# A change to a kernel

A Trainium2 kernel in raw Bass. Each change is traced through the code before it is run; then its result is given, and at the end why.

## The inputs

From the reference program:

~~~python
D_MODEL = 2048
BATCH = 1
SEQ = 256
DEPTH = 1
PLE_DIM = 256
D_FF = 5632
EPS = 1e-6
MLA_HEADS = 8
QK_NOPE = 128
QK_ROPE = 64
QK_HEAD = QK_NOPE + QK_ROPE
V_HEAD = 128
Q_LORA = 512
KV_LORA = 256
ROPE_BASE = 10000.0
Q_BLOCK = 128
MLA_OUT = MLA_HEADS * V_HEAD
MLA_IN = Q_LORA + KV_LORA + QK_ROPE
RWKV_HEAD = 64
RWKV_HEADS = 16
RWKV_DIM = RWKV_HEADS * RWKV_HEAD
DECAY_LORA = 64
AAA_LORA = 64
GATE_LORA = 128
GN_EPS = 64e-5
RWKV_IN = 3 * RWKV_DIM + DECAY_LORA + AAA_LORA + GATE_LORA
D_MIX = MLA_OUT + RWKV_DIM
D_IN = MLA_IN + RWKV_IN
kernel_name = "hymba_mla_rwkv7_macaron_ple"
~~~

The reference program's inputs, by name, type and shape:

~~~text
x: float32 [1, 256, 2048]
p: float32 [1, 1, 256, 256]
norm_ffn1: float32 [1, 2048]
w1_gate: float32 [1, 2048, 5632]
w1_up: float32 [1, 2048, 5632]
w1_down: float32 [1, 5632, 2048]
norm_mix: float32 [1, 2048]
w_in: float32 [1, 2048, 4160]
q_a_norm: float32 [1, 512]
w_q_b: float32 [1, 512, 1536]
kv_a_norm: float32 [1, 256]
w_kv_b: float32 [1, 256, 2048]
q_norm: float32 [1, 192]
k_norm: float32 [1, 192]
mu_shift: float32 [1, 3328]
w0: float32 [1, 1024]
w_w2: float32 [1, 64, 1024]
a0: float32 [1, 1024]
w_a2: float32 [1, 64, 1024]
w_g2: float32 [1, 128, 1024]
k_k: float32 [1, 1024]
k_a: float32 [1, 1024]
r_k: float32 [1, 16, 64]
ln_x_w: float32 [1, 1024]
ln_x_b: float32 [1, 1024]
w_out: float32 [1, 2048, 2048]
norm_ffn2: float32 [1, 2048]
w2_gate: float32 [1, 2048, 5632]
w2_up: float32 [1, 2048, 5632]
w2_down: float32 [1, 5632, 2048]
norm_ple: float32 [1, 2048]
w_ple_gate: float32 [1, 2048, 2048]
w_ple_proj: float32 [1, 256, 2048]
~~~

## The kernel

This version passes the check below. Parts that the changes do not touch are left out, as marked.

~~~python
from contextlib import ExitStack
import numpy as np
import concourse.bass as bass
from concourse import mybir
F32 = mybir.dt.float32
F32R = mybir.dt.float32r
U32 = mybir.dt.uint32
ALU = mybir.AluOpType
ACT = mybir.ActivationFunctionType
X_AXIS = mybir.AxisListType.X
P = 128
SEQ, D, FF, PLE = 256, 2048, 5632, 256
TT = SEQ // P
# ... lines 14 to 17 left out
Q_LORA, KV_LORA = 512, 256
MLA_IN = Q_LORA + KV_LORA + ROPE
RH, RN = 16, 64
# ... lines 21 to 24 left out
EPS, GN_EPS = 1e-6, 64e-5
CHUNK = 64
NCHUNK = SEQ // CHUNK
# ... lines 28 to 41 left out
PROJ = FFN2 + FFN_BLOCKS
GATE = PROJ + 2
BLOCKS = GATE + 16
def block_width(n):
    if WIN <= n < QB:
# ... lines 47 to 53 stand in the diff
    rate = -np.exp(-0.5)
    parts = {
        "ident": s == t,
        "cum_in": rate * (same & (s <= t)),
        "cum_ex": rate * (same & (s < t)),
        "cum_all": rate * ((s // CHUNK) == np.arange(2)[None, :]),
        "mask_b": np.concatenate([-1.0 * (same & (s < t)), same & (s <= t)], 1),
        "mask_k": np.concatenate([same & (s < t), same & (s <= t)], 1),
        "mask_bt": -1.0 * (same & (s > t)),
        "two_heads": (s // RN) == (t // RN),
# ... lines 64 to 80 left out
def hybrid_layer(nc, table, w, out, DEBUG=None):
    where = constant_table()[1]
    ctx = ExitStack()
    with ctx:
# ... lines 85 to 104 left out
        HT = base[0]
# ... lines 106 to 114 left out
        def const(name):
            a, n = where[name]
            return con[:, a:a + n]
# ... lines 118 to 160 left out
        alpha = sb("alpha", [P, TT, 256])
        B_ = sb("B_", [P, TT, 256])
        Kd = sb("Kd", [P, TT, 256])
        R_ = sb("R_", [P, TT, 256])
        vv = sb("vv", [P, TT, 256])
        gg = sb("gg", [P, TT, 256])
        bonus = sb("bonus", [P, TT, 256])
        lnc = sb("lnc", [P, 2, 256])
# ... lines 169 to 171 left out
        X = sb("X", [P, 8, P], at=HT)
        Q = sb("Q", [P, 8, P], at=HT + 4096)
        XT = sb("XT", [P, 8, P])
        AB = sb("AB", [P, 8, 256])
        AK = sb("AK", [P, 8, 256])
        FT = sb("FT", [P, 8, P])
        PCM = sb("PCM", [P, NCHUNK, 2, P])
# ... lines 179 to 181 left out
        U = sb("U", [P, TT, 256])
        S = sb("S", [P, 2, P])
        oo = sb("oo", [P, TT, 256])
        tmp = sb("tmp", [P, TT, 256])
        hsg = sb("hsg", [P, 2, 8])
        wl3 = sb("wl3", [P, 3, 256])
        hsf = sb("hsf", [P, 2, 8])
        pc = sb("pc", [P, 2, NCHUNK])
        base[0] = WHI0
        zz = sb("zz", [P, TT, 3, 256])
        pv3 = sb("pv3", [P, TT, 3, 256])
        gc = sb("gc", [P, 6, 256])
        aa = sb("aa", [P, TT, 256])
        sigw = sb("sigw", [P, TT, 256])
        ggn = sb("ggn", [P, TT, 256])
# ... lines 197 to 203 left out
        bon = sb("bon", [P, TT, 256])
        assert base[0] <= WHI0 + 4 * BLK * (WHI + WLO)
        z_dram = nc.dram_tensor("z_scratch", [SEQ + 1, RWKV_IN], F32, kind="Internal").ap()
        PS = ctx.enter_context(nc.psum_tensor("PS", [P, 8, COLS], F32))
        ident = const("ident")
        def sem(name):
            return ctx.enter_context(nc.semaphore(name))
        ident_loaded, gains_loaded, x_loaded, con_loaded = map(sem, ("ident_loaded", "gains_loaded", "x_loaded", "con_loaded"))
        raw_loaded = [sem(f"raw_loaded{k}") for k in range(RAW)]
        hi_ready, lo_ready, block_used = map(sem, ("hi_ready", "lo_ready", "block_used"))
        gains_turned, banks_read = sem("gains_turned"), sem("banks_read")
        xT_turned, xT_hi_ready, xT_ready = map(sem, ("xT_turned", "xT_hi_ready", "xT_ready"))
        squares, var_ready, rstd_ready = sem("squares"), sem("var_ready"), sem("rstd_ready")
# ... lines 217 to 223 stand in the diff
        lora_mixed, lora_curved, lora_turned, lora_ready = map(sem, ("lora_mixed", "lora_curved", "lora_turned", "lora_ready"))
        lat_squares, lat_turned, lat_hi, lat_ready = map(sem, ("lat_squares", "lat_turned", "lat_hi", "lat_ready"))
        q_evac, kv_evac, q_squares, q_summed, k_squares = map(sem, ("q_evac", "kv_evac", "q_squares", "q_summed", "k_squares"))
        qkn_ready, v4_ready, qk_turned, qT_ready, kT_ready = map(sem, ("qkn_ready", "v4_ready", "qk_turned", "qT_ready", "kT_ready"))
        scored, neg_max, exps, probs_ready, probs_turned = map(sem, ("scored", "neg_max", "exps", "probs_ready", "probs_turned"))
        PT_a, PT_v, attended, head_hi, heads_out = map(sem, ("PT_a", "PT_v", "attended", "head_hi", "heads_out"))
# ... lines 230 to 236 stand in the diff
        y_done, y_ready, w1_done, w1_ready, w2_done, w2_ready = map(
            sem, ("y_done", "y_ready", "w1_done", "w1_ready", "w2_done", "w2_ready"))
        ws_done, u_ready, rs_copied, ds_done, s_ready, ou_done, ou_read = map(
            sem, ("ws_done", "u_ready", "rs_copied", "ds_done", "s_ready", "ou_done", "ou_read"))
        o_ready, o_turned = sem("o_ready"), sem("o_turned")
        proj_evac, p_loaded, p_turned, p_hi, p_ready, gate_ready, y_added, stored = map(
            sem, ("proj_evac", "p_loaded", "p_turned", "p_hi", "p_ready", "gate_ready", "y_added", "stored"))
# ... lines 244 to 247 left out
        def load_block(sp, n, src, it=0):
            kt, c = src.shape[1], src.shape[2]
            if n >= RAW:
                sp.wait_ge(lo_ready, n - RAW + 1 + 12 * it)
            sp.dma_start(raw[:, n % RAW, 0:kt * c].rearrange("p (k c) -> p k c", k=kt), src).then_inc(
                raw_loaded[n % RAW], 16)
        def split_hi(act, n, it=0):
# ... lines 255 to 261 left out
        def split_lo(dve, n, it=0):
# ... lines 263 to 270 left out
        def products(pe, n, hi, lo, kts, banks, cols, first, last, it=0):
            pe.wait_ge(lo_ready, n + 1 + 12 * it)
            wd = cols * len(banks)
            for j, kt in enumerate(kts):
                for t in range(TT):
                    for g in range(len(banks)):
                        acc = PS[:, banks[g][t], 0:cols]
# ... lines 278 to 315 left out
        def h_turn(pe, f, i, it=0):
# ... lines 317 to 323 left out
        def down(pe, f, n, i, it=0):
# ... lines 325 to 346 left out
        def silu(act, f, B, it=0):
# ... lines 348 to 351 left out
        def hT_part_hi(act, f, i, it=0):
# ... lines 353 to 370 left out
        def hidden(dve, f, n, i, it=0):
# ... lines 372 to 377 left out
        def hT_part_lo(dve, f, i, it=0):
# ... lines 379 to 382 left out
        def update_x(dve, n, j, factor, it=0):
# ... lines 384 to 445 left out
        def z_out(act, ci):
# ... lines 447 to 450 left out
            for t in range(TT):
                dst = zl[:, t, :] if ci == 0 else zm[:, t, 0:cols] if ci == 1 else zm[:, t, Q_LORA:MLA_IN] if ci == 2 \
# ... lines 453 to 455 left out
        def act_w_in(act):
            act.wait_ge(rstd_ready, 2)
            for s in range(4 * NCH):
# ... lines 459 to 472 left out
                if s == 25:
                    act.wait_ge(lat_turned, 1)
                    for kt in range(6):
                        dst = hT_hi[:, kt, :] if kt < 4 else kvT_hi[:, kt - 4, :]
# ... lines 477 to 512 left out
        def link(dve, ins, per=0, it=0):
# ... lines 514 to 583 left out
        def pe_mla(pe):
            with pe.Fori(0, HEADS // 4) as it:
# ... lines 586 to 601 left out
                for hh in range(4):
                    acc = PS[:, 2 + hh // 2, (hh % 2) * SEQ:(hh % 2 + 1) * SEQ]
# ... lines 604 to 606 left out
                for k in range(3):
                    pe.wait_ge(probs_ready, 2 * it + (1 if k == 0 else 2))
                    for hh in range(4):
                        src = sc0[:, hh, :] if k == 0 else sc1[:, hh, (k - 1) * P:k * P]
# ... lines 611 to 642 left out
        def dve_mla(dve):
            first, per = links[0], MLA_LINKS
            q4 = q[:, :, :].rearrange("p t (h d) -> p t h d", h=HEADS)
            kv4 = kv[:, :, :].rearrange("p t (h d) -> p t h d", h=HEADS)
            with dve.Fori(0, HEADS // 4) as it:
                def chain(ins):
                    link(dve, ins, per, it)
# ... lines 650 to 659 left out
                for i, (sc, n) in enumerate(((sc0, P), (sc1, SEQ))):
                    dve.wait_ge(scored, 2 * it + i + 1)
                    src = PS[:, 0, :].rearrange("p (h k) -> p h k", h=4) if i == 0 else \
# ... lines 663 to 680 left out
        GROUPS = RH // 4
        def pool_aux(pool):
# ... lines 683 to 695 left out
            pool.dma_start(mul[:, :], w["mu_shift"][3 * RD:].unsqueeze(0).broadcast_to([P, LORA])).then_inc(lora_loaded, 16)
            pool.dma_start(gqk[:, 0, :], w["q_norm"].unsqueeze(0).broadcast_to([P, QK])).then_inc(gqk_loaded, 16)
            pool.dma_start(gqk[:, 1, :], w["k_norm"].unsqueeze(0).broadcast_to([P, QK])).then_inc(gqk_loaded, 16)
# ... lines 699 to 702 left out
                pool.wait_ge(z_evac, ci + 1)
                c = (ci - 3) * COLS
                pool.dma_start(z_dram[1:SEQ + 1, c:c + COLS].rearrange("(t p) c -> p t c", p=P), zst[:, ci % 2, :, :]).then_inc(
                    z_stored[ci % 2], 16)
# ... lines 707 to 723 stand in the diff
                c = bass.ds(256 * r + k * RD, 256)
                sp.dma_start(zz[:, :, k, :], z_dram[1:SEQ + 1, c].rearrange("(t p) c -> p t c", p=P)).then_inc(group_loaded, 16)
                sp.dma_start(pv3[:, :, k, :], z_dram[0:SEQ, c].rearrange("(t p) c -> p t c", p=P)).then_inc(group_loaded, 16)
                sp.dma_start(gc[:, k, :], w["mu_shift"][c].unsqueeze(0).broadcast_to([P, 256])).then_inc(group_loaded, 16)
            for k, name in enumerate(("k_k", "k_a", "r_k")):
                v = w[name] if name != "r_k" else w[name].rearrange("h n -> (h n)")
                sp.dma_start(gc[:, 3 + k, :], v[cols].unsqueeze(0).broadcast_to([P, 256])).then_inc(group_loaded, 16)
            for k, (m, b) in enumerate((("w_w2", "w0"), ("w_a2", "a0"))):
                sp.dma_start(wl3[0:64, k, :], w[m][:, cols]).then_inc(group_loaded, 16)
                sp.dma_start(wl3[64:65, k, :], w[b][cols].unsqueeze(0)).then_inc(group_loaded, 16)
            sp.dma_start(wl3[:, 2, :], w["w_g2"][:, cols]).then_inc(group_loaded, 16)
        def norm_loads(sp, r):
            for k, name in enumerate(("ln_x_w", "ln_x_b")):
                sp.dma_start(lnc[:, k, :], w[name][bass.ds(256 * r, 256)].unsqueeze(0).broadcast_to([P, 256])).then_inc(norm_loaded, 16)
        def sp_rwkv(sp):
            sp.wait_ge(z_stored[0], 48)
            sp.wait_ge(z_stored[1], 48)
            sp.wait_ge(heads_out, 2)
# ... lines 742 to 754 stand in the diff
            return a.rearrange("p s (b two l) -> p s b two l", two=2, l=l)[:, :, :, 0, :]
        HALF_BANKS = ((6, 4, 5), (7, 2, 3))
        def pe_gates(pe, r, part):
            if part == 0:
                pe.wait_ge(heads_out, 1 + r) if not isinstance(r, int) or r else pe.wait_ge(heads_out, 2)
                pe.wait_ge(group_loaded, LOADS * r + LOADS)
                for k in range(2):
                    for t in range(TT):
                        ins = nc.tensor.matmul(PS[:, k, t * 256:(t + 1) * 256], lora_t[0:65, k, t * P:(t + 1) * P],
                                               wl3[0:65, k, :], start=True, stop=True)
            elif part == 1:
                pe.wait_ge(gates_ready, 2 * r + 2)
                for t in range(TT):
                    nc.tensor.matmul(PS[:, 0, t * 256:(t + 1) * 256], lora_t[:, 2, t * P:(t + 1) * P], wl3[:, 2, :],
                                     start=True, stop=True)
                    ins = nc.tensor.matmul(PS[:, 1, t * 256:(t + 1) * 256], const("cum_in"), sigw[:, t, :], start=True, stop=True)
            else:
                pe.wait_ge(exps_ready, 5 * r + 3)
                for t in range(TT):
                    nc.tensor.matmul(PS[:, 0, t * 256:(t + 1) * 256], const("cum_ex"), sigw[:, t, :], start=True, stop=True)
                    for pr in range(2):
                        ins = nc.tensor.matmul(PS[:, 1, pr * 4 + 2 * t:pr * 4 + 2 * t + 2], sigw[:, t, pr * P:(pr + 1) * P],
                                               const("cum_all"), start=True, stop=True)
            ins.then_inc(lora_out, 1)
        def systems(lo=0, hi=8):
            return [(s, s // 4, (s // 2) % 2, s % 2) for s in range(lo, hi)]
        def pe_scores(pe, r):
            for k, src in enumerate((alpha, B_, Kd, R_)):
# ... lines 783 to 785 left out
                for pr in range(2):
                    for t in range(TT):
                        ins = nc.tensor.transpose(PS[:, k, (2 * pr + t) * P:(2 * pr + t + 1) * P],
                                                  src[:, t, pr * P:(pr + 1) * P], ident)
                ins.then_inc(turned, 1)
            pe.wait_ge(AR_a, 3 * r + 3)
            pe.wait_ge(AR_v, 3 * r + 3)
            if not isinstance(r, int):
                pe.wait_ge(ou_read, r)
            for s, t, pr, par in systems():
                ins = nc.tensor.matmul(PS[:, 4 + s // 2, (s % 2) * 256:(s % 2 + 1) * 256], BTm[:, par, pr, t * P:(t + 1) * P],
                                       ART[:, pr, t, :, :], start=True, stop=True)
                if s % 2:
                    ins.then_inc(ab_done, 1)
            for s, t, pr, par in systems():
                ins = nc.tensor.matmul(PS[:, s // 2, (s % 2) * 256:(s % 2 + 1) * 256], KTm[:, par, pr, t * P:(t + 1) * P],
                                       ART[:, pr, t, :, :], start=True, stop=True)
                if s % 2:
                    ins.then_inc(ak_done, 1)
            for s, t, pr, par in systems():
                if s % 4 == 0:
                    pe.wait_ge(ab_ready, 4 * r + s // 4 + 1)
                ins = nc.tensor.matmul(PS[:, 4 + s // 4, (s % 4) * P:(s % 4 + 1) * P], ART[:, pr, t, 0, :],
# ... lines 809 to 835 stand in the diff
            for s, t, pr, par in systems():
                ins = nc.tensor.matmul(PS[:, 3 * t, (s % 4) * P:(s % 4 + 1) * P], AK[:, s, 0:P], vv[:, t, pr * P:(pr + 1) * P],
                                       start=True, stop=True)
            ins.then_inc(y_done, 1)
            pe.wait_ge(inv_ready, 20 * r + 20)
            for s, t, pr, par in systems():
                ins = nc.tensor.matmul(PS[:, 1 + t, (s % 4) * P:(s % 4 + 1) * P], alpha[:, t, pr * P:(pr + 1) * P], X[:, s, :],
                                       start=True, stop=True)
            ins.then_inc(w1_done, 1)
            pe.wait_ge(y_ready, 2 * r + 2)
            for s, t, pr, par in systems():
                ins = nc.tensor.matmul(PS[:, 6 + t, (s % 4) * P:(s % 4 + 1) * P], X[:, s, :], Y[:, 2 * (s // 2):2 * (s // 2) + 2, :],
                                       start=True, stop=True)
            ins.then_inc(w2_done, 1)
            pe.wait_ge(w1_ready, r + 1)
            for c in range(NCHUNK):
                t, rows = c // 2, slice((c % 2) * CHUNK, (c % 2 + 1) * CHUNK)
                pe.wait_ge(s_ready, 4 * r + c + 1)
                for pr in range(2):
                    ins = nc.tensor.matmul(PS[:, 4, pr * P:(pr + 1) * P], W1T[:, pr, t, :], S[:, pr, :], start=True, stop=True)
                ins.then_inc(ws_done, 1)
                if c:
                    pe.wait_ge(rs_copied, 4 * r + c)
# ... lines 859 to 882 stand in the diff
            ins.then_inc(o_turned, 1)
        def pe_rwkv(pe):
# ... lines 885 to 896 stand in the diff
            return a.rearrange("p (t c) -> p t c", t=TT)
        def act_gates(act, r, part):
            act.wait_ge(lora_out, 3 * r + part + 1)
            if part == 0:
                for k, dst in enumerate((sigw, aa)):
                    nc.scalar.activation(dst[:, :, :], tiles(PS[:, k, :]), ACT.Sigmoid).then_inc(gates_ready, 1)
            elif part == 1:
                nc.scalar.activation(ggn[:, :, :], tiles(PS[:, 0, :]), ACT.Copy).then_inc(exps_ready, 1)
                nc.scalar.activation(pinv[:, :, :], tiles(PS[:, 1, :]), ACT.Exp, scale=-1.0).then_inc(exps_ready, 1)
                nc.scalar.activation(pin[:, :, :], tiles(PS[:, 1, :]), ACT.Exp).then_inc(exps_ready, 1)
            else:
# ... lines 908 to 913 stand in the diff
            for par in range(2):
                rows = slice(par * RN, (par + 1) * RN)
# ... lines 916 to 935 stand in the diff
            act.wait_ge(y_done, r + 1)
            for t in range(TT):
                yt = Y[:, 4 * t:4 * t + 4, :].rearrange("p (a b) c -> p a b c", b=2)
                for par in range(2):
                    ins = nc.scalar.activation(yt[:, :, par, :], own_half(PS[:, 3 * t, :], par), ACT.Copy)
                ins.then_inc(y_ready, 1)
            act.wait_ge(w2_done, r + 1)
            for t in range(TT):
                wt = W2[:, t, :].rearrange("p (a b c) -> p a b c", a=2, b=2)
                for par in range(2):
                    ins = nc.scalar.activation(wt[:, :, par, :], own_half(PS[:, 6 + t, :], par), ACT.Copy)
                ins.then_inc(w2_ready, 1)
            for c in range(NCHUNK):
                rows = slice((c % 2) * CHUNK, (c % 2 + 1) * CHUNK)
                act.wait_ge(ws_done, 8 * r + 2 * c + 2)
                nc.scalar.activation(oo[rows, c // 2, :], PS[rows, 5, 0:256], ACT.Copy).then_inc(rs_copied, 1)
        def act_out(act, r):
            act.wait_ge(o_turned, r + 1)
            nc.scalar.activation(xT_hi[:, bass.ds(2 * r + HEADS, 2), :], PS[:, 0, :].rearrange("p (a s) -> p a s", a=2),
                                 ACT.Copy).then_inc(head_hi, 1)
        def act_rwkv(act):
# ... lines 957 to 977 stand in the diff
            def chain(ins):
                link(dve, ins, *loop)
            def tt(o, a, b, op):
# ... lines 981 to 1040 stand in the diff
                                    const("mask_bt").unsqueeze(1).broadcast_to([P, 4, P]), ALU.mult).then_inc(ft_ready, 1)
                dve.wait_ge(xinit, 2 * r + 2)
                dve.wait_ge(ft_ready, 2 * r + 2)
                dve.wait_ge(ab_ready, 4 * r + 4)
# ... lines 1045 to 1054 stand in the diff
                            if not (k and last):
# ... lines 1056 to 1063 stand in the diff
                for par in range(2):
                    rows = slice(par * RN, (par + 1) * RN)
                    src = PS[rows, 1:3, :].rearrange("p t (a q c) -> p a t q c", a=2, q=2)[:, :, :, par, :]
                    ins = v.tensor_copy(W1T[rows, :, :, :], src)
                    if par:
                        ins.then_inc(w1_ready, 1)
                    else:
                        chain(ins)
                dve.wait_ge(w2_ready, 2 * r + 2)
                for c in range(NCHUNK):
                    rows = slice((c % 2) * CHUNK, (c % 2 + 1) * CHUNK)
                    dve.wait_ge(ws_done, 8 * r + 2 * c + 1)
# ... lines 1076 to 1111 stand in the diff
                                f32(xT_hi[:, bass.ds(2 * r + HEADS, 2), :]), ALU.subtract).then_inc(heads_out, 1)
            v.memset(BTm[:, :, :, :], 0.0)
            v.memset(KTm[:, :, :, :], 0.0)
            chain(v.memset(Q[:, :, :], 0.0))
# ... lines 1116 to 1139 stand in the diff
        @block.sync
        def _(sp):
            sp.dma_start(ident, table[:, 0:P]).then_inc(ident_loaded, 16)
            for k, (name, n) in enumerate((("norm_ffn1", 16), ("norm_mix", 16), ("norm_ffn2", 16), ("norm_ple", 16),
                                           ("q_a_norm", 4), ("kv_a_norm", 2))):
# ... lines 1145 to 1148 left out
            def ffn_loads(B, g, u, d):
# ... lines 1150 to 1152 left out
                def downs(n, rows, it=0):
                    for j in range(4):
                        load_block(sp, n + j, w[d].rearrange("(k p) n -> p k n", p=P)[:, rows, j * COLS:(j + 1) * COLS], it)
                up_or_gate(g, B, slice(0, COLS))
                up_or_gate(u, B + 4, slice(0, COLS))
# ... lines 1158 to 1188 left out
        def _(pool):
# ... lines 1190 to 1197 left out
        def _(pe):
# ... lines 1199 to 1238 left out
        def _(act):
# ... lines 1240 to 1289 left out
        def _(dve):
# ... lines 1291 to 1353 left out
~~~

## The check

Each version is built for the chip and then run in the instruction-level simulator with its race detector on. The run must end, and the outputs must be finite and agree with the reference within bounds. A version can fail by a data race, a semaphore race, a deadlock, NaN or inf, wrong values, a read of memory that it has not written, or a refusal by the build. The simulator fills memory that was never written with NaN and refuses most reads of bytes that still belong to an earlier tile. The race detector takes semaphore waits and drains, with what follows from them, as order. Queue order serves between TensorE's matmuls and transposes, except in the row-tile case below; on another engine it does not order a compute instruction's write after an earlier compute instruction's read, whatever the distance. It also counts as data races, when nothing orders them, two engines on one PSUM bank and 32-partition quadrant, reads included; two matmuls from different row tiles of one tiling mode into one bank and quadrant; and two Pool instructions in which different Q7 cores both read or both write the same 16 partitions, the cores being counted from each operand's start partition. A wait on an engine's compute instruction covers its earlier compute instructions. Most reads of SBUF or PSUM bytes last written under another tensor's name are refused, padding included.

## Change 1, to the kernel above

~~~diff
--- before.py
+++ after.py
@@ -47,7 +47,7 @@
         return 4 * WIN_CHUNKS[(n - WIN) // 4][1]
     return BLK
 LEVELS = (1, 2, 4, 8, 16, 32)
-MLA_LINKS, RWKV_LINKS = 7, 28
+MLA_LINKS, RWKV_LINKS, POOL_LINKS = 7, 17, 6
 def constant_table():
     s, t = np.arange(P)[:, None], np.arange(P)[None, :]
     same = (s // CHUNK) == (t // CHUNK)
@@ -217,7 +217,7 @@
         qk_var, qk_rstd = sem("qk_var"), sem("qk_rstd")
         silu_ready, h_ready, h_turned, hT_hi_ready, hT_ready = map(
             sem, ("silu_ready", "h_ready", "h_turned", "hT_hi_ready", "hT_ready"))
-        vec, act_chain, zero_row = sem("vec"), sem("act_chain"), sem("zero_row")
+        vec, pool_chain, zero_row = sem("vec"), sem("pool_chain"), sem("zero_row")
         z_evac, lora_stored, zero_stored = sem("z_evac"), sem("lora_stored"), sem("zero_stored")
         z_stored = [sem(f"z_stored{k}") for k in range(2)]
         lora_loaded, gqk_loaded = sem("lora_loaded"), sem("gqk_loaded")
@@ -230,7 +230,9 @@
         group_loaded, norm_loaded, lora_out, gates_ready, exps_ready = map(
             sem, ("group_loaded", "norm_loaded", "lora_out", "gates_ready", "exps_ready"))
         kk_var, kk_pow, out_var, out_pow = map(sem, ("kk_var", "kk_pow", "out_var", "out_pow"))
-        front_ready, handed, turned, AR_a, AR_v = map(sem, ("front_ready", "handed", "turned", "AR_a", "AR_v"))
+        front_ready, v_handed, handed, turned, AR_a, AR_v = map(
+            sem, ("front_ready", "v_handed", "handed", "turned", "AR_a", "AR_v"))
+        shift_ready, PCM_ready, out_centred = sem("shift_ready"), sem("PCM_ready"), sem("out_centred")
         ab_done, ak_done, ft_done, ab_ready, ak_ready, ft_ready = map(
             sem, ("ab_done", "ak_done", "ft_done", "ab_ready", "ak_ready", "ft_ready"))
         xinit, inv_q, inv_qs, inv_x, inv_ready = map(sem, ("xinit", "inv_q", "inv_qs", "inv_x", "inv_ready"))
@@ -707,17 +709,58 @@
             for k in range(2):
                 pool.wait_ge(qk_var, k + 1)
                 power(ssq[:, k, :, :].rearrange("p t h -> p (t h)"), "minus_half", qk_rstd)
-            def kk_norm(r):
+            pool_rwkv(pool)
+        bonus_ready = sem("bonus_ready")
+        def bc_t(a):
+            return a.unsqueeze(1).broadcast_to([P, TT, 256])
+        def by_head(a):
+            return a.rearrange("p t (h n) -> p (t h) n", n=RN)
+        def per_head(a):
+            return a.unsqueeze(2).broadcast_to([P, 8, RN])
+        def pool_rwkv(pool):
+            g = nc.gpsimd
+            steps = [0, 0, 0]
+            def tt(o, a, b, op):
+                steps[0] += 1
+                g.tensor_tensor(o, a, b, op).then_inc(pool_chain, 1)
+                pool.wait_ge(pool_chain, steps[0] + steps[1] * steps[2] if steps[1] else steps[0])
+            def shift(r):
+                pool.wait_ge(group_loaded, LOADS * r + LOADS)
+                tt(pv3[:, :, :, :], pv3[:, :, :, :], zz[:, :, :, :], ALU.subtract)
+                tt(pv3[:, :, :, :], pv3[:, :, :, :], gc[:, 0:3, :].unsqueeze(1).broadcast_to([P, TT, 3, 256]), ALU.mult)
+                g.tensor_tensor(zz[:, :, :, :], zz[:, :, :, :], pv3[:, :, :, :], ALU.add).then_inc(shift_ready, 1)
                 pool.wait_ge(kk_var, r + 1)
                 power(hsf[:, 0, :], "half", kk_pow)
-            def out_factor(r):
+            def chunk_decay(r):
+                pool.wait_ge(exps_ready, 5 * r + 5)
+                g.tensor_tensor(PCM[:, :, :, :], const("two_heads").unsqueeze(1).unsqueeze(1).broadcast_to([P, NCHUNK, 2, P]),
+                                pc[:, :, :].rearrange("p a c -> p c a").unsqueeze(3).broadcast_to([P, NCHUNK, 2, P]),
+                                ALU.mult).then_inc(PCM_ready, 1)
+            def finish(r):
+                o_ = oo[:, :, :]
                 pool.wait_ge(out_var, r + 1)
                 power(hsg[:, 1, :], "minus_half", out_pow)
-            kk_norm(0)
+                pool.wait_ge(out_pow, r + 1)
+                pool.wait_ge(norm_loaded, 32 * r + 32)
+                tt(by_head(o_), by_head(o_), per_head(hsg[:, 1, :]), ALU.mult)
+                tt(o_, o_, bc_t(lnc[:, 0, :]), ALU.mult)
+                tt(o_, o_, bc_t(lnc[:, 1, :]), ALU.add)
+                tt(o_, o_, bonus[:, :, :], ALU.add)
+                g.tensor_tensor(o_, o_, gg[:, :, :], ALU.mult).then_inc(o_ready, 1)
+            shift(0)
+            chunk_decay(0)
+            first = steps[0]
             with pool.Fori(0, GROUPS - 1) as it:
-                kk_norm(it + 1)
-                out_factor(it)
-            out_factor(GROUPS - 1)
+                steps[1:] = [POOL_LINKS, it]
+                shift(it + 1)
+                pool.wait_ge(s_ready, 4 * it + 4)
+                chunk_decay(it + 1)
+                pool.wait_ge(handed, 2 * it + 2)
+                finish(it)
+            assert steps[0] - first == POOL_LINKS, steps[0] - first
+            steps[:] = [first + POOL_LINKS * (GROUPS - 1), 0, 0]
+            pool.wait_ge(handed, 2 * GROUPS)
+            finish(GROUPS - 1)
         def rwkv_loads(sp, r):
             cols = bass.ds(256 * r, 256)
             for k in range(3):
@@ -742,13 +785,14 @@
             rwkv_loads(sp, 0)
             norm_loads(sp, 0)
             with sp.Fori(0, GROUPS - 1) as it:
-                sp.wait_ge(handed, 3 * it + 3)
+                sp.wait_ge(v_handed, it + 1)
                 sp.wait_ge(front_ready, 4 * it + 4)
                 rwkv_loads(sp, it + 1)
                 sp.wait_ge(heads_out, 3 + it)
                 norm_loads(sp, it + 1)
         LOADS = 16 * (9 + 3 + 4 + 1)
         INV = LEVELS[1:]
+        EARLY, LATER = (0, 1), (2, 3, 4)
         def odd_cols(a, l):
             return a.rearrange("p s (b two l) -> p s b two l", two=2, l=l)[:, :, :, 1, :]
         def even_cols(a, l):
@@ -809,27 +853,32 @@
                                        BTm[:, par, pr, t * P:(t + 1) * P], start=True, stop=True)
                 if s % 4 == 3:
                     ins.then_inc(ft_done, 1)
-        def pe_inverse(pe, r, nxt):
-            for n, l in enumerate(INV):
+        def pe_inverse(pe, r, levels, nxt):
+            for n in levels:
                 for h in range(2):
                     pe.wait_ge(inv_ready, 20 * r + (2 if n == 0 else 4 * n + 2 * h))
                     for s, *_ in systems(4 * h, 4 * h + 4):
                         ins = nc.tensor.matmul(PS[:, HALF_BANKS[h][0], (s % 4) * P:(s % 4 + 1) * P], FT[:, s, :], X[:, s, :],
                                                start=True, stop=True)
                     ins.then_inc(inv_q, 1)
-                if nxt is not None and 1 <= n <= 3:
-                    pe_gates(pe, nxt, n - 1)
+                if nxt is not None and n in LATER:
+                    pe_gates(pe, nxt, n - LATER[0])
                 for h in range(2):
                     pe.wait_ge(inv_qs, 10 * r + 2 * n + h + 1)
                     for s, *_ in systems(4 * h, 4 * h + 4):
                         ins = nc.tensor.matmul(PS[:, HALF_BANKS[h][1], (s % 4) * P:(s % 4 + 1) * P], XT[:, s, :], Q[:, s, :],
                                                start=True, stop=True)
                     ins.then_inc(inv_x, 1)
-                    if l != INV[-1]:
+                    if n < len(INV) - 1:
                         for s, *_ in systems(4 * h, 4 * h + 4):
                             ins = nc.tensor.matmul(PS[:, HALF_BANKS[h][2], (s % 4) * P:(s % 4 + 1) * P], Q[:, s, :], XT[:, s, :],
                                                    start=True, stop=True)
                         ins.then_inc(inv_x, 1)
+        def own_tokens(pe, t):
+            for s, _, pr, par in systems(4 * t, 4 * t + 4):
+                ins = nc.tensor.matmul(PS[:, 6 + t, (s % 4) * P:(s % 4 + 1) * P], AB[:, s, P:256], U[:, t, pr * P:(pr + 1) * P],
+                                       start=False, stop=True)
+            ins.then_inc(ou_done, 1)
         def pe_state(pe, r):
             pe.wait_ge(ak_ready, 4 * r + 4)
             pe.wait_ge(handed, 3 * r + 3)
@@ -859,24 +908,27 @@
                 for pr in range(2):
                     ins = nc.tensor.matmul(PS[:, 5, pr * P:(pr + 1) * P], ART[:, pr, t, 1, :], S[:, pr, :], start=True, stop=True)
                 ins.then_inc(ws_done, 1)
-                pe.wait_ge(u_ready, 4 * r + c + 1)
                 if c < NCHUNK - 1:
-                    if c == 0:
-                        pe.wait_ge(w2_ready, 2 * r + 2)
                     for pr in range(2):
                         cc = slice(pr * P, (pr + 1) * P)
-                        nc.tensor.matmul(PS[:, 6, cc], B_[rows, t, cc], U[rows, t, cc], start=True, stop=False)
-                        ins = nc.tensor.matmul(PS[:, 6, cc], Kd[rows, t, cc], vv[rows, t, cc], start=False, stop=True)
+                        nc.tensor.matmul(PS[:, 0, cc], ident, S[:, pr, :], start=True, stop=False)
+                        nc.tensor.matmul(PS[:, 0, cc], Kd[rows, t, cc], vv[rows, t, cc], start=False, stop=False)
+                    pe.wait_ge(u_ready, 4 * r + c + 1)
+                    for pr in range(2):
+                        cc = slice(pr * P, (pr + 1) * P)
+                        ins = nc.tensor.matmul(PS[:, 0, cc], B_[rows, t, cc], U[rows, t, cc], start=False, stop=True)
                     ins.then_inc(ds_done, 1)
-            pe.wait_ge(s_ready, 4 * r + 4)
-            for s, t, pr, par in systems():
-                acc, cc = PS[:, 6 + t, (s % 4) * P:(s % 4 + 1) * P], slice(pr * P, (pr + 1) * P)
-                nc.tensor.matmul(acc, AB[:, s, P:256], U[:, t, cc], start=True, stop=False)
-                ins = nc.tensor.matmul(acc, AK[:, s, P:256], vv[:, t, cc], start=False, stop=True)
-            ins.then_inc(ou_done, 1)
+                if c < 2:
+                    pe.wait_ge(w2_ready, 2 * r + c + 1)
+                    for s, t_, pr, par in systems(4 * c, 4 * c + 4):
+                        nc.tensor.matmul(PS[:, 6 + c, (s % 4) * P:(s % 4 + 1) * P], AK[:, s, P:256],
+                                         vv[:, c, pr * P:(pr + 1) * P], start=True, stop=False)
+                if c == 2:
+                    own_tokens(pe, 0)
+            pe.wait_ge(u_ready, 4 * r + 4)
+            own_tokens(pe, 1)
         def pe_out(pe, r):
             pe.wait_ge(o_ready, r + 1)
-            pe.wait_ge(ak_ready, 4 * r + 8) if not isinstance(r, int) else None
             for pr in range(2):
                 for t in range(TT):
                     ins = nc.tensor.transpose(PS[:, 0, (2 * pr + t) * P:(2 * pr + t + 1) * P], oo[:, t, pr * P:(pr + 1) * P], ident)
@@ -885,12 +937,14 @@
             for part in range(3):
                 pe_gates(pe, 0, part)
             pe_scores(pe, 0)
+            pe_inverse(pe, 0, EARLY, None)
             with pe.Fori(0, GROUPS - 1) as it:
-                pe_inverse(pe, it, it + 1)
+                pe_inverse(pe, it, LATER, it + 1)
                 pe_state(pe, it)
                 pe_scores(pe, it + 1)
+                pe_inverse(pe, it + 1, EARLY, None)
                 pe_out(pe, it)
-            pe_inverse(pe, GROUPS - 1, None)
+            pe_inverse(pe, GROUPS - 1, LATER, None)
             pe_state(pe, GROUPS - 1)
             pe_out(pe, GROUPS - 1)
         def tiles(a):
@@ -908,6 +962,10 @@
                 nc.scalar.activation(pex[:, :, :], tiles(PS[:, 0, :]), ACT.Exp).then_inc(exps_ready, 1)
                 nc.scalar.activation(pc[:, :, :], PS[:, 1, 0:8].rearrange("p (a c) -> p a c", a=2), ACT.Exp).then_inc(exps_ready, 1)
         def act_scores(act, r, before):
+            if before is not None:
+                act.wait_ge(ou_done, 2 * before + 2)
+            act.wait_ge(bonus_ready, r + 1)
+            nc.scalar.activation(vv[:, :, :], zz[:, :, 2, :], ACT.Copy).then_inc(v_handed, 1)
             act.wait_ge(turned, 4 * r + 1)
             nc.scalar.activation(ART[:, :, :, 0, :], PS[:, 0, :].rearrange("p (a t c) -> p a t c", a=2, t=TT), ACT.Copy).then_inc(AR_a, 1)
             act.wait_ge(turned, 4 * r + 2)
@@ -916,20 +974,21 @@
                 nc.scalar.activation(BTm[rows, par, :, :], PS[rows, 1, :].rearrange("p (a c) -> p a c", a=2), ACT.Copy).then_inc(AR_a, 1)
             for dst in (X, XT):
                 nc.scalar.activation(dst[:, :, :], ident.unsqueeze(1).broadcast_to([P, 8, P]), ACT.Copy).then_inc(xinit, 1)
+        def act_hand_over(act, r, before):
             if before is not None:
                 act.wait_ge(o_ready, before + 1)
-            for dst, src in ((gg, ggn[:, :, :]), (bonus, bon[:, :, :]), (vv, zz[:, :, 2, :])):
-                act.wait_ge(bonus_ready, r + 1)
-                nc.scalar.activation(dst[:, :, :], src, ACT.Copy).then_inc(handed, 1)
-        def act_inverse(act, r, nxt):
-            for n, l in enumerate(INV):
+            for dst, src in ((gg, ggn), (bonus, bon)):
+                nc.scalar.activation(dst[:, :, :], src[:, :, :], ACT.Copy).then_inc(handed, 1)
+        def act_inverse(act, r, levels, nxt):
+            for n in levels:
+                l = INV[n]
                 for h in range(2):
                     act.wait_ge(inv_q, 10 * r + 2 * n + h + 1)
                     nc.scalar.activation(odd_cols(Q[:, 4 * h:4 * h + 4, :], l),
                                          odd_cols(PS[:, HALF_BANKS[h][0], :].rearrange("p (s c) -> p s c", s=4), l),
                                          ACT.Copy).then_inc(inv_qs, 1)
-                if nxt is not None and 1 <= n <= 3:
-                    act_gates(act, nxt, n - 1)
+                if nxt is not None and n in LATER:
+                    act_gates(act, nxt, n - LATER[0])
         def own_half(bank, par):
             return bank.rearrange("p (a b c) -> p a b c", a=2, b=2)[:, :, par, par * RN:(par + 1) * RN]
         def act_state(act, r):
@@ -957,21 +1016,18 @@
             for part in range(3):
                 act_gates(act, 0, part)
             act_scores(act, 0, None)
+            act_hand_over(act, 0, None)
+            act_inverse(act, 0, EARLY, None)
             with act.Fori(0, GROUPS - 1) as it:
-                act_inverse(act, it, it + 1)
+                act_inverse(act, it, LATER, it + 1)
                 act_state(act, it)
                 act_scores(act, it + 1, it)
+                act_inverse(act, it + 1, EARLY, None)
+                act_hand_over(act, it + 1, it)
                 act_out(act, it)
-            act_inverse(act, GROUPS - 1, None)
+            act_inverse(act, GROUPS - 1, LATER, None)
             act_state(act, GROUPS - 1)
             act_out(act, GROUPS - 1)
-        bonus_ready = sem("bonus_ready")
-        def bc_t(a):
-            return a.unsqueeze(1).broadcast_to([P, TT, 256])
-        def by_head(a):
-            return a.rearrange("p t (h n) -> p (t h) n", n=RN)
-        def per_head(a):
-            return a.unsqueeze(2).broadcast_to([P, 8, RN])
         def dve_rwkv(dve):
             v = nc.vector
             loop = [0, 0]
@@ -981,60 +1037,51 @@
                 chain(v.tensor_tensor(o, a, b, op))
             def front(r, step):
                 r_, k_, v_ = zz[:, :, 0, :], zz[:, :, 1, :], zz[:, :, 2, :]
-                if step == 0:
-                    dve.wait_ge(group_loaded, LOADS * r + LOADS)
-                    tt(pv3[:, :, :, :], pv3[:, :, :, :], zz[:, :, :, :], ALU.subtract)
-                elif step == 1:
-                    tt(pv3[:, :, :, :], pv3[:, :, :, :], gc[:, 0:3, :].unsqueeze(1).broadcast_to([P, TT, 3, 256]), ALU.mult)
-                elif step == 2:
-                    tt(zz[:, :, :, :], zz[:, :, :, :], pv3[:, :, :, :], ALU.add)
-                elif step == 3:
+                if step == 1:
+                    dve.wait_ge(shift_ready, r + 1)
                     tt(kk[:, :, :], k_, bc_t(gc[:, 3, :]), ALU.mult)
                     tt(tmn[:, :, :], kk[:, :, :], kk[:, :, :], ALU.mult)
                     v.reduce_sum(hsf[:, 0, :], by_head(tmn[:, :, :]), axis=X_AXIS).then_inc(kk_var, 1)
-                elif step == 4:
+                elif step == 2:
                     dve.wait_ge(kk_pow, r + 1)
                     chain(v.tensor_scalar(hsf[:, 0, :], hsf[:, 0, :], 1e-12, None, ALU.max))
                     chain(v.reciprocal(hsf[:, 0, :], hsf[:, 0, :]))
                     tt(by_head(kk[:, :, :]), by_head(kk[:, :, :]), per_head(hsf[:, 0, :]), ALU.mult)
-                elif step == 5:
+                elif step == 3:
                     dve.wait_ge(gates_ready, 2 * r + 2)
                     chain(v.scalar_tensor_tensor(tmn[:, :, :], aa[:, :, :], -1.0, bc_t(gc[:, 4, :]), ALU.add, ALU.mult))
                     chain(v.scalar_tensor_tensor(k2[:, :, :], tmn[:, :, :], 1.0, k_, ALU.add, ALU.mult))
                     tt(bb[:, :, :], kk[:, :, :], aa[:, :, :], ALU.mult)
-                elif step == 6:
+                elif step == 4:
                     tt(tmn[:, :, :], r_, k2[:, :, :], ALU.mult)
                     tt(tmn[:, :, :], tmn[:, :, :], bc_t(gc[:, 5, :]), ALU.mult)
-                elif step == 7:
+                elif step == 5:
                     chain(v.reduce_sum(hsf[:, 1, :], by_head(tmn[:, :, :]), axis=X_AXIS))
                     v.tensor_tensor(bon[:, :, :].rearrange("p t (h n) -> p t h n", n=RN), v_.rearrange("p t (h n) -> p t h n", n=RN),
                                     hsf[:, 1, :].rearrange("p (t h) -> p t h", t=TT).unsqueeze(3).broadcast_to([P, TT, 4, RN]),
                                     ALU.mult).then_inc(bonus_ready, 1)
-            STEPS = 8
+            STEPS = 6
             def with_decay(r):
                 dve.wait_ge(exps_ready, 5 * r + 5)
                 for o, a, b in ((alpha, pex, kk), (B_, bb, pinv), (Kd, pinv, k2)):
                     v.tensor_tensor(o[:, :, :], a[:, :, :], b[:, :, :], ALU.mult).then_inc(front_ready, 1)
                 v.tensor_tensor(R_[:, :, :], pin[:, :, :], zz[:, :, 0, :], ALU.mult).then_inc(front_ready, 1)
-                tt(PCM[:, :, :, :], const("two_heads").unsqueeze(1).unsqueeze(1).broadcast_to([P, NCHUNK, 2, P]),
-                   pc[:, :, :].rearrange("p a c -> p c a").unsqueeze(3).broadcast_to([P, NCHUNK, 2, P]), ALU.mult)
             def joins(l, k, n):
                 return const(f"join{l}")[:, 64 * k:64 * k + 64].rearrange("p (b l) -> p b l", l=l).unsqueeze(1).broadcast_to(
                     [P, n, 64 // l, l]).bitcast(U32)
-            def scores(r, before):
+            def scores(r):
                 dve.wait_ge(turned, 4 * r + 3)
                 for par in range(2):
                     rows = slice(par * RN, (par + 1) * RN)
                     v.tensor_copy(KTm[rows, par, :, :], PS[rows, 2, :].rearrange("p (a c) -> p a c", a=2)).then_inc(AR_v, 1)
                 dve.wait_ge(turned, 4 * r + 4)
                 v.tensor_copy(ART[:, :, :, 1, :], PS[:, 3, :].rearrange("p (a t c) -> p a t c", a=2, t=TT)).then_inc(AR_v, 1)
-                for dst, mask, done, ready, b0 in ((AB, "mask_b", ab_done, ab_ready, 4), (AK, "mask_k", ak_done, ak_ready, 0)):
+                def masked(dst, mask, done, ready, b0):
                     for g in range(4):
                         dve.wait_ge(done, 4 * r + g + 1)
                         v.tensor_tensor(dst[:, 2 * g:2 * g + 2, :], PS[:, b0 + g, :].rearrange("p (s c) -> p s c", s=2),
                                         const(mask).unsqueeze(1).broadcast_to([P, 2, 256]), ALU.mult).then_inc(ready, 1)
-                    if before is not None:
-                        out_norm(before, 0 if dst is AB else 1)
+                masked(AB, "mask_b", ab_done, ab_ready, 4)
                 for g in range(2):
                     dve.wait_ge(ft_done, 2 * r + g + 1)
                     v.tensor_tensor(FT[:, 4 * g:4 * g + 4, :], PS[:, 4 + g, :].rearrange("p (s c) -> p s c", s=4),
@@ -1045,10 +1092,11 @@
                 v.memset(gate_step[:, 2:3], 0.0)
                 v.copy_predicated(odd_cols(X[:, :, :], 1), joins(1, 0, 8), odd_cols(AB[:, :, 0:P], 1)).then_inc(inv_ready, 1)
                 v.copy_predicated(even_cols(XT[:, :, :], 1), joins(1, 1, 8), even_cols(FT[:, :, :], 1)).then_inc(inv_ready, 1)
-            def inverse(r, nxt):
-                for n, l in enumerate(INV):
+                masked(AK, "mask_k", ak_done, ak_ready, 0)
+            def inverse(r, levels, nxt, before):
+                for n in levels:
+                    l, last = INV[n], n == len(INV) - 1
                     for h in range(2):
-                        last = l == INV[-1]
                         dve.wait_ge(inv_x, 18 * r + 4 * n + (h + 1 if last else 2 * h + 2))
                         v.memset(gate_step[:, h:h + 1], 0.0)
                         for k, (dst, cols_) in enumerate(((X, odd_cols), (XT, even_cols))):
@@ -1056,8 +1104,10 @@
                                 src = PS[:, HALF_BANKS[h][1 + k], :].rearrange("p (s c) -> p s c", s=4)
                                 v.copy_predicated(cols_(dst[:, 4 * h:4 * h + 4, :], l), joins(l, k, 4),
                                                   cols_(src, l)).then_inc(inv_ready, 1)
-                        if nxt is not None and 2 * n + h < STEPS:
-                            front(nxt, 2 * n + h)
+                        if nxt is not None:
+                            front(nxt, 2 * (n - LATER[0]) + h)
+                        if before is not None and (n, h) == (0, 0):
+                            out_centre(before)
             def state(r):
                 v.memset(S[:, :, :], 0.0).then_inc(s_ready, 1)
                 dve.wait_ge(w1_done, r + 1)
@@ -1076,36 +1126,28 @@
                     v.scalar_tensor_tensor(U[rows, c // 2, :], PS[rows, 4, 0:256], -1.0, W2[rows, c // 2, :],
                                            ALU.mult, ALU.subtract).then_inc(u_ready, 1)
                     if c < NCHUNK - 1:
+                        if c == 0:
+                            dve.wait_ge(PCM_ready, r + 1)
                         dve.wait_ge(ds_done, 3 * r + c + 1)
-                        sv = S[:, :, :]
-                        tt(sv, sv, PS[:, 6, 0:256].rearrange("p (a c) -> p a c", a=2), ALU.add)
-                        v.tensor_tensor(sv, sv, PCM[:, c, :, :], ALU.mult).then_inc(s_ready, 1)
+                        v.tensor_tensor(S[:, :, :], PS[:, 0, 0:256].rearrange("p (a c) -> p a c", a=2), PCM[:, c, :, :],
+                                        ALU.mult).then_inc(s_ready, 1)
             def add_inner(r):
-                dve.wait_ge(ou_done, r + 1)
                 dve.wait_ge(rs_copied, 4 * r + 4)
                 for t in range(TT):
+                    dve.wait_ge(ou_done, 2 * r + t + 1)
                     for par in range(2):
                         o = oo[:, t, :].rearrange("p (a b c) -> p a b c", a=2, b=2)[:, :, par, :]
                         ins = v.tensor_tensor(o, o, own_half(PS[:, 6 + t, :], par), ALU.add)
                 ins.then_inc(ou_read, 1)
                 dve.wait_ge(ou_read, r + 1)
-            def out_norm(r, part):
+            def out_centre(r):
                 o_ = oo[:, :, :]
-                if part == 0:
-                    chain(v.reduce_sum(hsg[:, 0, :], by_head(o_), axis=X_AXIS))
-                    chain(v.tensor_scalar(hsg[:, 0, :], hsg[:, 0, :], 1.0 / RN, None, ALU.mult))
-                    tt(by_head(o_), by_head(o_), per_head(hsg[:, 0, :]), ALU.subtract)
-                    tt(tmp[:, :, :], o_, o_, ALU.mult)
-                    chain(v.reduce_sum(hsg[:, 1, :], by_head(tmp[:, :, :]), axis=X_AXIS))
-                    v.tensor_scalar(hsg[:, 1, :], hsg[:, 1, :], 1.0 / RN, GN_EPS, ALU.mult, ALU.add).then_inc(out_var, 1)
-                else:
-                    dve.wait_ge(out_pow, r + 1)
-                    dve.wait_ge(norm_loaded, 32 * r + 32)
-                    tt(by_head(o_), by_head(o_), per_head(hsg[:, 1, :]), ALU.mult)
-                    tt(o_, o_, bc_t(lnc[:, 0, :]), ALU.mult)
-                    tt(o_, o_, bc_t(lnc[:, 1, :]), ALU.add)
-                    tt(o_, o_, bonus[:, :, :], ALU.add)
-                    v.tensor_tensor(o_, o_, gg[:, :, :], ALU.mult).then_inc(o_ready, 1)
+                chain(v.reduce_sum(hsg[:, 0, :], by_head(o_), axis=X_AXIS))
+                chain(v.tensor_scalar(hsg[:, 0, :], hsg[:, 0, :], 1.0 / RN, None, ALU.mult))
+                tt(by_head(o_), by_head(o_), per_head(hsg[:, 0, :]), ALU.subtract)
+                tt(tmp[:, :, :], o_, o_, ALU.mult)
+                chain(v.reduce_sum(hsg[:, 1, :], by_head(tmp[:, :, :]), axis=X_AXIS))
+                v.tensor_scalar(hsg[:, 1, :], hsg[:, 1, :], 1.0 / RN, GN_EPS, ALU.mult, ALU.add).then_inc(out_var, 1)
             def out_lo(r):
                 dve.wait_ge(head_hi, 3 + r)
                 v.tensor_tensor(xT_lo[:, bass.ds(2 * r + HEADS, 2), :], PS[:, 0, :].rearrange("p (a s) -> p a s", a=2),
@@ -1116,24 +1158,25 @@
             for step in range(STEPS):
                 front(0, step)
             with_decay(0)
-            scores(0, None)
+            scores(0)
+            inverse(0, EARLY, None, None)
             first = links[0]
             with dve.Fori(0, GROUPS - 1) as it:
                 loop[:] = [RWKV_LINKS, it]
-                inverse(it, it + 1)
+                inverse(it, LATER, it + 1, None)
                 state(it)
                 with_decay(it + 1)
                 add_inner(it)
-                scores(it + 1, it)
+                scores(it + 1)
+                inverse(it + 1, EARLY, None, it)
                 out_lo(it)
             assert links[0] - first == RWKV_LINKS, links[0] - first
             links[0] = first + RWKV_LINKS * (GROUPS - 1)
             loop[:] = [0, 0]
-            inverse(GROUPS - 1, None)
+            inverse(GROUPS - 1, LATER, None, None)
             state(GROUPS - 1)
             add_inner(GROUPS - 1)
-            out_norm(GROUPS - 1, 0)
-            out_norm(GROUPS - 1, 1)
+            out_centre(GROUPS - 1)
             out_lo(GROUPS - 1)
         def cols_of(name, c, n, k0, k1):
             return w[name].rearrange("(k p) n -> p k n", p=P)[:, k0:k1, c:c + n]
~~~

### Trace

1. Hunks in order.
   - Constants: `RWKV_LINKS` 28 to 17, new `POOL_LINKS` 6.
   - Semaphores: `act_chain` becomes `pool_chain`; `v_handed`, `shift_ready`, `PCM_ready`, `out_centred` are new.
   - Pool: takes the token shift (`pv3`, `zz`), `PCM` and the end of the output norm (`oo`). `bonus_ready` and the helpers move up.
   - SP: waits on `v_handed` instead of `handed`. `EARLY` and `LATER` are added.
   - PE: `pe_inverse` takes levels. `own_tokens` uses banks 6 and 7. `pe_state` builds the new state in bank 0. `pe_out` drops its `ak_ready` wait. Early levels move ahead of `pe_out`.
   - ACT: `vv` is copied in `act_scores`; `gg` and `bonus` are copied in `act_hand_over`.
   - DVE: `front` has six steps. The AK mask moves behind the first `inv_ready` pair. The state update is one op. `out_centre` stands inside the early inverse.

2. Link counts. DVE body: `front` steps 1 to 5 give 2+3+3+2+1 = 11, `state` gives 1 for W1T, `out_centre` gives 5; the sum is 17. Pool body: `shift` 2, `finish` 4; the sum is 6. Both asserts hold. Prologue Pool count is 2, so trip 0 waits 3 to 8 and trip 1 waits 9 to 14, matching `steps[0] + steps[1] * steps[2]`.

3. Names. `power` is now called inside `pool_rwkv`, outside `pool_aux`. Its definition stands in left-out lines, so its scope cannot be settled. Remaining uses of `act_chain` in left-out lines cannot be settled either. `bonus_ready` is bound before the block bodies run.

4. Token shift. Does DVE read `zz` before Pool has written it? Pool ends with `.then_inc(shift_ready, 1)` and DVE opens step 1 with `dve.wait_ge(shift_ready, r + 1)`. That closes it. Each Pool `tt` waits on its own increment, so the in-place chain is ordered. All Pool operands are SBUF, which is legal; the Trainium skill says GpSimd cannot touch PSUM.

5. `vv` in group 0: `act.wait_ge(bonus_ready, r + 1)` orders the copy after the shift. In trip `it`, `act.wait_ge(ou_done, 2 * before + 2)` orders it after the last PE use of the old `vv`. `ou_done` rises twice per group, once per `own_tokens`, so trip 0 needs 2 and gets 2. Closed.

6. Scores to the early inverse, group 0. PE's AB products fill banks 4 to 7 and its AK products fill banks 0 to 3 (`PS[:, s // 2, ...]`); FT products reuse 4 and 5. DVE then runs `masked(AB...)`, reads FT from banks 4 and 5, makes the two `copy_predicated` writes, each `.then_inc(inv_ready, 1)`, and only after them `masked(AK, "mask_k", ak_done, ak_ready, 0)`, which reads banks 0, 1, 2, 3.
   PE passes `pe.wait_ge(inv_ready, 20 * r + (2 if n == 0 ...))` at value 2, before any of these AK reads is guaranteed.

7. Which banks does level n = 0 write? `HALF_BANKS = ((6, 4, 5), (7, 2, 3))`. The Q products go to 6 and 7, last read by `masked(AB)`, ahead of `inv_ready` 2: ordered. Half 0 then writes 4 and 5, whose FT reads also precede `inv_ready` 2: ordered. Half 1 writes bank 2 (`XT` times `Q`) and bank 3 (`Q` times `XT`).
   Does something hold half 1 until AK groups 2 and 3 have been read? The only further wait is `pe.wait_ge(inv_qs, 10 * r + 2 * n + h + 1)`, values 1 and 2. ACT raises `inv_qs` after `act.wait_ge(inv_q, ...)`, which PE itself raised. Neither chain passes through `ak_ready`.

8. Could an earlier ACT wait bring in `ak_ready`? In the prologue ACT runs `act_scores(0)`, with waits on `bonus_ready` and `turned`, then `act_hand_over(0)` with no wait, then `act_inverse` with `inv_q`. No. PE's own `ak_ready` wait stands in `pe_state`, later. DVE's `inv_x` wait orders DVE after PE, the wrong direction, and only after the mask.
   So a DVE read of banks 2 and 3 and a PE write to the same banks, all four quadrants, have no order between them. In the old code both masks preceded `inv_ready`, so that wait covered them. The Trainium skill's PSUM page says two engines on one bank and quadrant need a semaphore guard. The suspicion stands: a race in group 0, repeated for every `it + 1`.

9. `handed`. ACT raises it twice per group, for `gg` and `bonus`. The context line in `pe_state` still says `pe.wait_ge(handed, 3 * r + 3)`. For r = 0 it needs 3; after `act_hand_over(0)` the value is 2. The next increment lies in `act_hand_over(1, 0)`, behind `act_state(0)`, which opens with `act.wait_ge(y_done, r + 1)`. PE raises `y_done` only after the `handed` wait. PE and ACT wait on each other for ever at the first `pe_state`. Pool's own target, `2 * it + 2`, agrees with two increments per group, so the PE target is stale.

10. State. Bank 0 held AV for `t = 0` (`3 * t` is 0). ACT reads it before `y_ready`, and PE waits `y_ready` 2 before W2, hence before the bank 0 writes. DVE reads bank 0 for S and raises `s_ready`, which PE awaits before the next chunk. Closed. Between column ranges of bank 0 each group is opened and closed in turn inside the first loop, but the later B_ product uses `start=False` for `pr = 0` after `pr = 1` has issued `start=True`. `pr = 1`'s flag clears the bits of bank 0 on all quadrants, so the B_U product for `pr = 0` would overwrite rather than add, losing S and K'V there. The Trainium skill's PSUM page gives exactly that rule, two open groups in one bank. The same holds in banks 6 and 7, where four column slices take `start=True` before `own_tokens` adds. On the chip these would be wrong values, reached only past step 9.

11. `PCM`: Pool waits `s_ready` 4 * it + 4 before rewriting, after DVE's last read at c = 2. `oo`: Pool waits `out_var`, raised after DVE's chained ops, and `pe_out` waits `o_ready`. Both close.

12. Ranking. The unordered pair of step 8 lies in the prologue, at level 0 of the first inverse, and needs no particular timing, since no wait orders either side. The deadlock of step 9 is equally certain but comes at `pe_state(0)`, after the prologue and the later levels. The accumulation loss of step 10 comes after that. A detector that judges accesses as they are made meets the bank 2 and 3 conflict first; only one that reports at the end would let the hang come first. The forecast is a data race on PSUM banks 2 and 3 between the AK mask and the first inverse.

Verdict before the run: it fails with a data race (chance of passing: 2 in 100).

### Result

The version failed with a data race.

~~~text
PsumBankConflict: PSUM bank conflict (core 0): PE WRITE(PS) and the earlier DVE READ(PS) both use PSUM bank 2, partitions 0-31, and nothing orders them: the earlier instruction is DVE instruction #438 and engine PE is only synchronized with DVE instructions through #435.
Prior Instruction I-6502 : DVE TensorTensor wait:S[ak_done]>=3 out=[dt.float32@AK_113_set+1024:[[2048, 128], [1, 512]]] in=[dt.float32@PS_set+1024:[[4096, 128], [1, 512]], dt.float32@con_57_set+642:[[2308, 128], [0, 2], [1, 256]]] op=AluOpType.mult  update:S[ak_ready]++1
Current Instruction I-2759 :  PE Matmult wait:S[inv_qs]>=2 out=[dt.float32@PS_set+1024:[[4096, 128], [1, 128]]] in=[dt.float32@Q_110_set+512:[[1024, 128], [1, 128]], dt.float32@XT_111_set+512:[[1024, 128], [1, 128]]] start_tensor_calc=True stop_tensor_calc=True tile_size=(128, 128) tile_position=(0, 0) 
~~~

## Trying a fix

Step 8 found it: DVE I-6502 is the AK mask on `ak_done` 3, PE I-2759 the bank 2 product behind `inv_qs` 2. Half 1 needs `ak_ready`. Steps 9 and 10 also hold; level 4 likewise leaves ACT's reads of banks 0 and 1 unordered before `pe_state`.

~~~diff
--- before.py
+++ after.py
@@ -866,4 +866,6 @@
                 for h in range(2):
                     pe.wait_ge(inv_qs, 10 * r + 2 * n + h + 1)
+                    if n == 0 and h == 1:
+                        pe.wait_ge(ak_ready, 4 * r + 4)
                     for s, *_ in systems(4 * h, 4 * h + 4):
                         ins = nc.tensor.matmul(PS[:, HALF_BANKS[h][1], (s % 4) * P:(s % 4 + 1) * P], XT[:, s, :], Q[:, s, :],
@@ -875,12 +877,15 @@
                                                    start=True, stop=True)
                         ins.then_inc(inv_x, 1)
+            if nxt is not None:
+                pe.wait_ge(exps_ready, 5 * nxt + 5)
         def own_tokens(pe, t):
             for s, _, pr, par in systems(4 * t, 4 * t + 4):
-                ins = nc.tensor.matmul(PS[:, 6 + t, (s % 4) * P:(s % 4 + 1) * P], AB[:, s, P:256], U[:, t, pr * P:(pr + 1) * P],
-                                       start=False, stop=True)
+                acc, cc = PS[:, 6 + t, (s % 4) * P:(s % 4 + 1) * P], slice(pr * P, (pr + 1) * P)
+                nc.tensor.matmul(acc, AK[:, s, P:256], vv[:, t, cc], start=True, stop=False)
+                ins = nc.tensor.matmul(acc, AB[:, s, P:256], U[:, t, cc], start=False, stop=True)
             ins.then_inc(ou_done, 1)
         def pe_state(pe, r):
             pe.wait_ge(ak_ready, 4 * r + 4)
-            pe.wait_ge(handed, 3 * r + 3)
+            pe.wait_ge(v_handed, r + 1)
             for s, t, pr, par in systems():
                 ins = nc.tensor.matmul(PS[:, 3 * t, (s % 4) * P:(s % 4 + 1) * P], AK[:, s, 0:P], vv[:, t, pr * P:(pr + 1) * P],
@@ -912,16 +917,13 @@
                     for pr in range(2):
                         cc = slice(pr * P, (pr + 1) * P)
-                        nc.tensor.matmul(PS[:, 0, cc], ident, S[:, pr, :], start=True, stop=False)
-                        nc.tensor.matmul(PS[:, 0, cc], Kd[rows, t, cc], vv[rows, t, cc], start=False, stop=False)
+                        nc.tensor.matmul(PS[:, pr, 0:P], ident, S[:, pr, :], start=True, stop=False)
+                        nc.tensor.matmul(PS[:, pr, 0:P], Kd[rows, t, cc], vv[rows, t, cc], start=False, stop=False)
                     pe.wait_ge(u_ready, 4 * r + c + 1)
                     for pr in range(2):
                         cc = slice(pr * P, (pr + 1) * P)
-                        ins = nc.tensor.matmul(PS[:, 0, cc], B_[rows, t, cc], U[rows, t, cc], start=False, stop=True)
+                        ins = nc.tensor.matmul(PS[:, pr, 0:P], B_[rows, t, cc], U[rows, t, cc], start=False, stop=True)
                     ins.then_inc(ds_done, 1)
                 if c < 2:
                     pe.wait_ge(w2_ready, 2 * r + c + 1)
-                    for s, t_, pr, par in systems(4 * c, 4 * c + 4):
-                        nc.tensor.matmul(PS[:, 6 + c, (s % 4) * P:(s % 4 + 1) * P], AK[:, s, P:256],
-                                         vv[:, c, pr * P:(pr + 1) * P], start=True, stop=False)
                 if c == 2:
                     own_tokens(pe, 0)
@@ -1130,6 +1132,5 @@
                             dve.wait_ge(PCM_ready, r + 1)
                         dve.wait_ge(ds_done, 3 * r + c + 1)
-                        v.tensor_tensor(S[:, :, :], PS[:, 0, 0:256].rearrange("p (a c) -> p a c", a=2), PCM[:, c, :, :],
-                                        ALU.mult).then_inc(s_ready, 1)
+                        v.tensor_tensor(S[:, :, :], PS[:, 0:2, 0:P], PCM[:, c, :, :], ALU.mult).then_inc(s_ready, 1)
             def add_inner(r):
                 dve.wait_ge(rs_copied, 4 * r + 4)
~~~

The `ak_ready` wait orders all four mask reads before half 1. `exps_ready` 5 * nxt + 5 closes the gate reads, and `v_handed` r + 1 removes the circular wait. State groups get separate banks, bank 1 being free after `w1_ready`; token pairs close before the next slice starts. Link totals stay 17 and 6. The risk is another unordered reuse among tiles moved across engines, or in left-out lines; it seems moderate. Chance of passing: 80 in 100.

The patched version passed the check.

The run confirms that the patched version passes, though it was not run on a chip. The `ak_ready` wait cures the reported race. The cures for steps 9 and 10 and the `exps_ready` wait passed together, so none is proven alone. Given up: any overlap of level 0's half 1 with the AK mask, the token AK products issued ahead of `U`, now inside `own_tokens`, and any overlap of `pe_state`'s first products with ACT's last gate reads.

## Why change 1 failed

The rule is the detector's bank rule, which the PSUM page cited in step 8 also gives: two engines on one bank and quadrant need an order, whatever the columns. A wait on `inv_ready` covers only the DVE instructions up to its increment. Before the change both masks preceded that increment, so its wait covered the AK reads as well. By that page an overlap on trn2 raises `PSUM_COLLISION` and mostly gives the reader wrong data, so on the chip the AK mask can read wrong values (not run).

The trace in hindsight. Steps 6 to 8 decided it: the mask read left outside `inv_ready` 2, half 1's banks 2 and 3, and no `ak_ready` in the `inv_qs` chain.

Step 10, which the try says holds, is false in "each group is opened and closed in turn inside the first loop": the ident and Kd products both carry `stop=False`, so both groups stay open. Its clearing argument holds. The trace also missed that the Y and W1 products write banks 0 and 1 with no wait for ACT's reads in `act_gates(nxt, 2)`, now at n = 4.

The first run stopped before any of these places and before step 9's, so it settles none of them; the code does. Step 3 left its questions to left-out lines.

To carry over. When a PSUM read is moved behind the increment that used to publish it, list every later access to its banks by other engines, reads included, and check that some wait still reaches past that read. Recount the targets of any semaphore whose increments per trip change.
